# Two adaptive-norm layers with SSD, retention, latent attention and gated feed-forward

A Trainium2 kernel in raw Bass, and a series of changes to it. Each change is traced through the code, then its result is given.

The kernel runs `DEPTH` = 2 layers over 384 tokens kept on chip in `x`. Each layer normalises `x`, scales and shifts it by modulation rows computed from `cond`, runs SSD, retention and latent attention, projects them back into `x`, and then runs a gated feed-forward. The sync engine streams weights through the two slots of `stage` and the two slots of `adas`. The scalar and vector engines split weights and activations into a high and a low part, and the tensor engine multiplies the parts with three matmuls per product into banks of `ps`. Every engine has its own program with a loop over layers, and counting semaphores with per-layer offsets such as `L * NB` or `L * RSTD` are what order them.

## The inputs

The reference program's inputs, by name, type and shape:

~~~text
x_prompt: float32 [1, 128, 1024]
x_sample: float32 [1, 256, 1024]
c: float32 [1, 1024]
state_ssd: float32 [1, 2, 2, 8, 64, 64]
state_ret: float32 [1, 2, 2, 4, 64, 64]
cache_mla_ckv: float32 [1, 2, 128, 128]
cache_mla_krope: float32 [1, 2, 128, 32]
c_ctx: float32 [1024]
w_ada: float32 [2, 1024, 6144]
b_ada: float32 [2, 6144]
norm1_w: float32 [2, 1024]
w_in: float32 [2, 1024, 2736]
ssd_conv_w: float32 [2, 5, 768]
ssd_conv_b: float32 [2, 768]
ssd_dt_bias: float32 [2, 2, 8]
ssd_A_log: float32 [2, 2, 8]
ssd_D: float32 [2, 8]
ssd_norm_w: float32 [2, 512]
ret_decay_logit: float32 [2, 2, 4]
ret_gn_w: float32 [2, 256]
mla_q_norm_w: float32 [2, 256]
mla_w_uq: float32 [2, 256, 384]
mla_kv_norm_w: float32 [2, 128]
mla_w_ukv: float32 [2, 128, 512]
w_out: float32 [2, 1024, 1024]
norm2_w: float32 [2, 1024]
ffn_w1: float32 [2, 1024, 5632]
ffn_w2: float32 [2, 2816, 1024]
final_norm_w: float32 [1024]
~~~

## The kernel

This version passes the check below. Parts that the changes do not touch are left out, as marked.

~~~python
from contextlib import ExitStack
import numpy as np
import concourse.bass as bass
from concourse import mybir
F32 = mybir.dt.float32
F32R = mybir.dt.float32r
ALU = mybir.AluOpType
ACT = mybir.ActivationFunctionType
AX_X = mybir.AxisListType.X
P = 128
D = 1024
KD = D // P
DEPTH = 2
CTX, LAT = 128, 256
T = CTX + LAT
NCH = T // P
EPS = 1e-6
HS, HSG, NS = 8, 4, 64
HR, HM = 4, 4
RANKQ, RANKKV, ROPE, NOPE = 256, 128, 32, 64
DFF = 2816
KF = DFF // P
KH2 = KF // 2
SCALE = float(NOPE + ROPE) ** -0.5
CONVW = 5
PADT = T + 8
CONVT = T + 4
CS = (0, 132, 260)
LATC = CS[1]
BLK = KD * 2 * P
N_WIN, N_WOUT, N_F1, N_F2 = 12, 4, KF, 2 * KD
KW2 = KD // 2
F2BLK = KH2 * P
NB = N_WIN + N_WOUT + N_F1 + N_F2
ADA_TILES = 16
CW = 32
ADA_BESIDE = {1: (0, 1), 2: (2, 3), 3: (4, 5), 4: (6,), 5: (7,)}
def columns(*widths):
    return np.concatenate([[0], np.cumsum(widths)]).tolist()
(C_N1, C_N2, C_CW, C_CB, C_SN, C_GN, C_QN, C_KN, C_DSK, C_DTB, C_ALOG, C_LGB, C_LGC, C_H0S, C_H0R, C_CKV, C_KR,
 C_UQ, C_UKV, SMALLW) = columns(KD, KD, CONVW * 6, 6, 4, 2, 2, 1, 4, 16, 16, 8, 4, 512, 256, P, P, 768, 512)
(K_ID, K_U, K_L, K_SU, K_SL, K_BD, K_ONE, K_PF, K_PB, K_IP, K_IB, K_COS, K_SIN, K_PERM, K_PC, K_EPS, K_BADA, K_FN,
 K_COND, CONSTW) = columns(*[P] * 11, LAT, LAT, NOPE + ROPE, 2, 1, DEPTH * 48, KD, 2 * KD)
U_RQ, U_RK, U_RV, U_MQ, U_CKV, U_KR, U_Z, U_G = 0, 2, 4, 6, 8, 9, 10, 14
KR0 = NOPE
DVE_STEPS = 68
RSTD = 6
ATT = [(c, h) for c in range(NCH) for h in range(HM)]
NATT = len(ATT)
def program(nc, x_d, const_d, small_d, win_d, wdt_d, wout_d, wf1_d, wf2_d, wada_d, y_d, sssd_d, sret_d, ckv_d, kr_d):
    with ExitStack() as ctx:
        def sb(name, shape, dt=F32, stack=ctx):
            return stack.enter_context(nc.sbuf_tensor(name, shape, dt))
        def sem(name):
            return ctx.enter_context(nc.semaphore(name))
# ... lines 56 to 174 left out
        ps = ctx.enter_context(nc.psum_tensor("ps", [P, 8, 512], F32))
# ... lines 176 to 226 left out
        def cc(k, n=P):
            return const[:, k:k + n]
        def sc(k, n=1):
            return small[:, k:k + n]
        def spread(ap, n, shape):
            return ap.unsqueeze(len(shape)).to_broadcast([P, *shape[1:], n])
        def over(ap, n):
            return ap.unsqueeze(1).to_broadcast([ap.shape[0], n, ap.shape[1]])
# ... lines 235 to 238 left out
        STATE_JOBS = ((0, 0), (0, 1), (1, 0), (2, 1))
        block = ctx.enter_context(nc.Block())
        @block.sync
        def _(sp):
            def load_ada(r, k):
                sp.wait_ge(ada_used, r * KD + (k + 1))
                sp.dma_start(adas[:, k % 2, :], wada_d[r * KD + k]).then_inc(ada_in[k % 2], 16)
            def load_w(L, n, j, dst, src):
                sp.wait_ge(w_split, L * NB + n + 1)
                sp.dma_start(dst, src).then_inc(stage_in[j], 16)
            sp.dma_start(const[:], const_d).then_inc(const_in, 16)
            sp.dma_start(x[:], x_d).then_inc(x_in, 16)
            with sp.Fori(0, DEPTH) as L:
                for k in range(2):
                    load_ada(L * 3, k)
                sp.wait_ge(x_ready, L * 24 + 1)
                sp.dma_start(small[:], small_d[L]).then_inc(small_in, 16)
                load_w(L, 0, 0, stage[:, 0, 0:P], wdt_d[L])
                load_w(L, 1, 1, stage[:, 1, :], win_d[L * (N_WIN - 1)])
                for k in range(2, KD):
                    load_ada(L * 3, k)
                for n in range(2, N_WIN):
                    load_w(L, n, n % 2, stage[:, n % 2, :], win_d[L * (N_WIN - 1) + (n - 1)])
                    for k in ADA_BESIDE.get(n - 1, ()):
                        load_ada(L * 3 + 1, k)
                    if n == 8:
                        sp.wait_ge(ssd_state, L * 2 + 1)
                        sp.dma_start(sssd_d[L], sout[:].rearrange("p a b -> p (a b)")).then_inc(stored, 16)
                for i in range(2):
                    load_w(L, N_WIN + i, i, stage[:, i, :], wout_d[L * N_WOUT + i])
                for k in range(KD):
                    load_ada(L * 3 + 2, k)
                sp.wait_ge(ret_state, L * 4 + 2)
                sp.dma_start(sret_d[L], rout[:].rearrange("p a b c -> p (a b c)")).then_inc(stored, 16)
                sp.wait_ge(ck_ready, L * 3 + 3)
                sp.dma_start(ckv_d[L], ck[:, 0:CTX]).then_inc(stored, 16)
                sp.dma_start(kr_d[L], u[KR0:KR0 + ROPE, U_KR, 0:CTX]).then_inc(stored, 16)
                for i in range(2, N_WOUT):
                    load_w(L, N_WIN + i, i % 2, stage[:, i % 2, :], wout_d[L * N_WOUT + i])
                for j in range(2):
                    load_w(L, j + N_WIN + N_WOUT, j, stage[:, j, :], wf1_d[L * N_F1 + j])
                with sp.Fori(1, N_F1 // 2) as i:
                    for j in range(2):
                        load_w(L, i * 2 + (j + N_WIN + N_WOUT), j, stage[:, j, :], wf1_d[L * N_F1 + i * 2 + j])
                with sp.Fori(0, N_F2 // 2) as i:
                    for j in range(2):
                        load_w(L, i * 2 + (j + N_WIN + N_WOUT + N_F1), j, stage[:, j, 0:F2BLK],
                               wf2_d[L * N_F2 + i * 2 + j])
            for half in range(2):
                sp.wait_ge(y_ready, 4 * half + 4)
                sp.dma_start(y_d[:, 4 * half:4 * half + 4, :], sq[:, 4 * half:4 * half + 4, :]).then_inc(stored, 16)
            sp.wait_ge(stored, 16 * (4 * DEPTH + 2))
        @block.tensor
        def _(pe):
            mm, tp = nc.tensor.matmul, nc.tensor.transpose
            def split_mm(out, lhs, rhs, k, n):
                (ah, al), (bh, bl) = lhs, rhs
                mm(out, ah, bh, start=(k == 0), stop=False)
                mm(out, ah, bl, start=False, stop=False)
                return mm(out, al, bh, start=False, stop=(k == n - 1))
            def wtile(j, t):
                return whi[:, j, t * P:(t + 1) * P], wlo[:, j, t * P:(t + 1) * P]
            def hk(k, a=0, b=T):
                return h_hi[:, k, a:b], h_lo[:, k, a:b]
            def w_ready(L, n):
                pe.wait_ge(w_split, L * NB + n + 3)
            def wide_block(L, n, j):
                w_ready(L, n)
                for s in range(2):
                    for k in range(KD):
                        last = split_mm(ps[:, 2 * j + s, 0:T], wtile(j, 2 * k + s), hk(k), k, KD)
                last.then_inc(w_used, 1)
            def ada_block(r, k):
                if k == 0:
                    pe.wait_ge(mod_ready, r + 1)
                pe.wait_ge(ada_in[k % 2], r * 64 + 16 * (k // 2 + 1))
                for j in range(4):
                    last = mm(ps[j * CW:(j + 1) * CW, 4, :], cond[:, k, :], adas[:, k % 2, j * 512:(j + 1) * 512],
                              start=(k == 0), stop=(k == KD - 1))
                last.then_inc(ada_used, 1)
            def ada_turn(r):
                pe.wait_ge(ada_out, r + 1)
                for i in range(4):
                    last = tp(ps[:, 4, i * P:(i + 1) * P], adac[:, i * P:(i + 1) * P], ident)
                last.then_inc(ada_tr, 1)
            def mean_square(first):
                for k in range(KD):
                    pe.wait_ge(sq_ready, first + (k + 1))
                    last = mm(ps[:, 7, 0:T], ones, sq[:, k, :], start=(k == 0), stop=(k == KD - 1))
                last.then_inc(ms_ready, 1)
            pe.sem_inc(w_used, 2)
            pe.sem_inc(ada_used, 2)
            pe.wait_ge(cond_ready, 1)
            with pe.Fori(0, DEPTH) as L:
                mean_square(L * 16)
                for k in range(KD):
                    ada_block(L * 3, k)
                ada_turn(L * 3)
                w_ready(L, 0)
                for k in range(KD):
                    pe.wait_ge(h_ready, L * 16 + k + 1)
                    last = split_mm(ps[0:16, 0, 0:T], (whi[:, 0, k * 16:k * 16 + 16], wlo[:, 0, k * 16:k * 16 + 16]),
                                    hk(k), k, KD)
                last.then_inc(w_used, 1)
                def win_block(n):
                    if n == 2:
                        pe.wait_ge(dt_taken, L + 1)
                    if n >= 3:
                        pe.wait_ge(u_ready, L * (N_WIN - 1) + n - 2)
                    wide_block(L, n, n % 2)
                    for k in ADA_BESIDE.get(n, ()):
                        ada_block(L * 3 + 1, k)
                pe.wait_ge(dt_taken, L + 1)
                win_block(1)
                for c in range(NCH):
                    last = tp(ps[:, 5, c * 16:c * 16 + 16], nt[0:16, 0, c * P:c * P + P], const[0:16, K_ID:K_ID + 16])
                last.then_inc(dt_tr, 1)
                win_block(2)
                win_block(3)
                pe.wait_ge(loga_ready, L * 2 + 2)
                for d in range(2):
                    mm(ps[:, 5, d * 24:d * 24 + 24], tri[d], loga[:, :, d, :], start=True, stop=True)
                    mm(ps[:, 5, 48 + d * 24:72 + d * 24], after[d], loga[:, :, d, :], start=True, stop=True)
                for c, d in STATE_JOBS[2:]:
                    for g in range(2):
                        last = mm(ps[g * 64:g * 64 + 64, 5, 96 + d * 4:100 + d * 4], ones[:, 0:64],
# ... lines 365 to 369 left out
                def turn_values(c, bank):
                    for t in range(4):
                        last = tp(ps[:, bank, t * P:t * P + P], v[:, t, CS[c]:CS[c] + P], ident)
                    last.then_inc(tr_ps, 1)
# ... lines 374 to 382 left out
                for s, (c, d) in enumerate(STATE_JOBS):
                    pe.wait_ge(vte_ready, L * 4 + s + 1)
                    for g in range(2):
                        last = mm(ps[g * 64:g * 64 + 64, 6 + s // 2, d * 256:d * 256 + 256],
                                  bt[:, c, g * 64:g * 64 + 64], vte[s][:, g * 256:g * 256 + 256], start=True, stop=True)
                    last.then_inc(st_ps, 1)
                ada_turn(L * 3 + 1)
                pe.wait_ge(ssd_state, L * 2 + 2)
                for c in range(NCH):
                    for g in range(2):
                        q = 2 * c + g
                        rows = slice(g * 64, g * 64 + 64)
                        if q:
# ... lines 396 to 457 left out
                pe.wait_ge(ret_state, L * 4 + 4)
                pe.wait_ge(rstd_ready, L * RSTD + 3)
                for c in range(NCH):
                    if c:
# ... lines 462 to 535 left out
                pe.wait_ge(vm_ready, L * 4 + 4)
                def wout_tile(half, m, bank):
                    n = N_WIN + 2 * half + m // 4
                    if m % 4 == 0:
                        w_ready(L, n)
                    for k in range(KW2):
                        last = split_mm(ps[:, bank, 0:T], wtile(n % 2, (m % 4) * KW2 + k), hk(half * KW2 + k), k, KW2)
                    last.then_inc(w_used if m % 4 == 3 else wo_ps, 1)
                def keys(c):
                    return (0, 1) if c == 0 else (CTX, 3)
# ... lines 546 to 580 left out
                pe.wait_ge(mix_ready, L * KD + KD)
                for m in range(KD):
                    if m >= 4:
                        pe.wait_ge(x_ready, L * 24 + 6 + m)
                    wout_tile(1, m, m % 4)
                mean_square(L * 16 + KD)
                with pe.Fori(0, N_F1 // 2) as i:
                    pe.wait_ge(h_ready, L * 16 + 2 * KD)
                    for j in range(2):
                        pe.wait_ge(hid_ready, L * N_F1 + i * 2 + (j + 1))
                        wide_block(L, i * 2 + (j + N_WIN + N_WOUT), j)
                with pe.Fori(0, KD // 2) as i:
                    pe.wait_ge(hid_lo_ready, L * KF + KF)
                    for m in range(2):
# ... lines 595 to 603 left out
        def _(act):
            f = nc.scalar.activation
            def split_hi(L, n, j, width=BLK):
                act.wait_ge(w_used, L * NB + n + 1)
                act.wait_ge(stage_in[j], in_stage(L, n))
                f(whi[:, j, 0:width], stage[:, j, 0:width], ACT.Copy).then_inc(w_hi, 1)
            def in_stage(L, n):
                if isinstance(n, tuple):
                    i, k = n
                    return L * (16 * NB // 2) + i * 16 + 16 * (k // 2 + 1)
                return L * (16 * NB // 2) + 16 * (n // 2 + 1)
            def split_hi_at(L, i, k, j, width=BLK):
                act.wait_ge(w_used, L * NB + i * 2 + (k + 1))
                act.wait_ge(stage_in[j], in_stage(L, (i, k)))
                f(whi[:, j, 0:width], stage[:, j, 0:width], ACT.Copy).then_inc(w_hi, 1)
            def rstd(val, src, width, inv):
                act.wait_ge(ms_ready, val)
                act.wait_ge(rstd_ready, val)
                y = ny[:, 0:width, :]
                f(y, src, ACT.Ln, bias=eps, scale=inv).then_inc(ln_ready, 1)
                act.wait_ge(ln_ready, val)
                f(y, y, ACT.Exp, scale=-0.5).then_inc(y0_ready, 1)
            def squares(L, half):
                for k in range(KD):
                    act.wait_ge(x_ready, L * 24 + (k + 2 + KD if half else 1))
                    f(sq[:, k, :], x[:, k, :], ACT.Square).then_inc(sq_ready, 1)
            def modulate(L, half):
                a, b = (8, 0) if half == 0 else (32, 24)
                act.wait_ge(fact1 if half == 0 else fact2, L * 2 + 2)
                def high(k):
                    act.wait_ge(h_whole, L * 32 + half * 16 + 2 * k + 2)
                    f(h_hi[:, k, :], sq[:, k, :], ACT.Copy).then_inc(h_hi_ready, 1)
                for k in range(KD):
                    act.wait_ge(xn_ready, L * 16 + (half * KD + k + 1))
                    for s, (t0, t1) in enumerate(((0, CTX), (CTX, T))):
                        f(sq[:, k, t0:t1], sq[:, k, t0:t1], ACT.Identity, bias=modl[:, b + k, s:s + 1],
                          scale=modl[:, a + k, s:s + 1]).then_inc(h_whole, 1)
                    if k:
                        high(k - 1)
                high(KD - 1)
            def ffn_tile(L, i, j, width):
                act.wait_ge(w_used, L * NB + i * 2 + (j + N_WIN + N_WOUT + 3))
                act.wait_ge(hid_ready, L * N_F1 + i * 2 + (j + 1))
                f(ny[:, j, :], ps[:, 2 * j, 0:T], ACT.Silu).then_inc(silu_ready, 1)
                split_hi_at(L, i, N_WIN + N_WOUT + j + 2, j, width)
                act.wait_ge(hid_ready, L * N_F1 + i * 2 + (j + 3))
                f(hid_hi[:, bass.ds(i * 2 + j, 1), :], nt[:, j:j + 1, :], ACT.Copy).then_inc(hid_hi_ready, 1)
            def mix_high(L, k, src):
                if k < 6:
                    act.wait_ge(mix_src, L * 6 + k + 1)
                f(h_hi[:, k, :], src, ACT.Copy).then_inc(mix_hi, 1)
            def use_exp_and_ln():
                nc.scalar.preload_act_table_set("natural_log_exp_and_others")
            act.wait_ge(const_in, 16)
            act.wait_ge(zeroed, 2)
            f(cond[:, :, 0:2], cc(K_COND, 2 * KD).rearrange("p (k s) -> p k s", s=2), ACT.Silu).then_inc(cond_ready, 1)
            with act.Fori(0, DEPTH) as L:
                use_exp_and_ln()
                squares(L, 0)
                split_hi(L, 0, 0, P)
                split_hi(L, 1, 1)
                rstd(L * RSTD + 1, ps[:, 7:8, 0:T], 1, 1.0 / D)
                modulate(L, 0)
                def silu_channels(t):
                    act.wait_ge(conv_ready, L * 6 + t + 1)
                    f(v[:, t, :], v[:, t, :], ACT.Silu, bias=sc(C_CB + t)).then_inc(v_ready, 1)
                def win_out(n):
                    act.wait_ge(w_used, L * NB + n + 3)
                    if n:
                        b = 2 * (n % 2)
                        if n <= 3:
                            f(upad[:, 2 * n - 2:2 * n, 2:2 + CTX], ps[:, b:b + 2, 0:CTX], ACT.Copy)
                            last = f(upad[:, 2 * n - 2:2 * n, LATC + 2:LATC + 2 + LAT], ps[:, b:b + 2, CTX:T], ACT.Copy)
                        elif n == 8:
                            f(u[:, U_CKV, :], ps[:, b, 0:T], ACT.Copy)
                            last = f(u[:, U_KR, :], ps[:, b + 1, 0:T], ACT.Copy)
                        else:
                            last = f(u[:, 2 * n - 8:2 * n - 6, :], ps[:, b:b + 2, 0:T], ACT.Copy)
                        last.then_inc(u_ready, 1)
                    split_hi(L, n + 2, n % 2)
# ... lines 684 to 690 left out
                act.wait_ge(cum_ps, L + 1)
                f(cum[:].rearrange("p d c h -> p (d c h)"), ps[:, 5, 0:48], ACT.Copy).then_inc(cum_ready, 1)
                f(tedt[:].rearrange("p d c h -> p (d c h)"), ps[:, 5, 48:96], ACT.Exp).then_inc(cum_ready, 1)
                f(cd[:].rearrange("p d h -> p (d h)"), ps[:, 5, 96:104], ACT.Exp).then_inc(cum_ready, 1)
                for t in range(6):
                    silu_channels(t)
                use_exp_and_ln()
                win_out(4)
                for c in range(2):
                    act.wait_ge(tr_ps, L * 4 + c + 1)
                    f(xt[:, c, :], ps[:, 6 + c, :], ACT.Copy).then_inc(tr_ready, 1)
                act.wait_ge(tr_ps, L * 4 + 3)
                f(bt[:].rearrange("p c n -> p (c n)"), ps[:, 5, P:P + T], ACT.Copy).then_inc(tr_ready, 1)
                act.wait_ge(tr_ps, L * 4 + 4)
                f(xt[:, 2, :], ps[:, 6, :], ACT.Copy).then_inc(tr_ready, 1)
                win_out(5)
                for c in range(NCH):
# ... lines 708 to 715 left out
                        act.wait_ge(seg_ready, L * 6 + q + 1)
                        w = ew[:].rearrange("p d h i -> p (d h i)")
                        f(w, w, ACT.Exp).then_inc(e_ready, 1)
                        win_out(6 + q)
                act.wait_ge(u_ready, L * (N_WIN - 1) + N_WIN - 1)
                f(u[:, U_Z:U_Z + 6, :], u[:, U_Z:U_Z + 6, :], ACT.Silu).then_inc(gates_ready, 1)
                use_exp_and_ln()
                act.wait_ge(ssd_gated, L * 2 + 2)
                f(gsq[:], u[:, U_Z:U_Z + 4, :], ACT.Square).then_inc(gsq_ready, 1)
                for c in range(NCH):
                    act.wait_ge(kv_ps, L * 3 + c + 1)
                    f(kvt[:, c, :], ps[:, 5 + c, :], ACT.Copy).then_inc(kv_ready, 1)
                rstd(L * RSTD + 2, ps[:, 0:1, 0:T], 1, 1.0 / (HS * 64))
                act.wait_ge(w_used, L * NB + N_WIN + 2)
# ... lines 730 to 744 left out
                act.wait_ge(mix_ready, L * KD + 6)
                f(ck[:, P:2 * P], sc(C_CKV, P), ACT.Copy).then_inc(ck_ready, 1)
                f(kr[rrow, 0:CTX], u[rrow, U_KR, 0:CTX], ACT.Copy).then_inc(kr_ready, 1)
                f(kr[rrow, CTX:2 * P], small[rrow, C_KR:C_KR + P], ACT.Copy).then_inc(kr_ready, 1)
                act.wait_ge(rstd_ready, L * RSTD + 4)
                f(nt[:], u[:, U_MQ:U_MQ + 2, :], ACT.Square).then_inc(gsq_ready, 1)
                rstd(L * RSTD + 4, ps[:, 7:8, 0:T], 1, 1.0 / RANKQ)
                act.wait_ge(rstd_ready, L * RSTD + 5)
                f(nt[:, 0, :], u[:, U_CKV, :], ACT.Square).then_inc(gsq_ready, 1)
                rstd(L * RSTD + 5, ps[:, 7:8, 0:T], 1, 1.0 / RANKKV)
                for h in range(HM):
                    act.wait_ge(q_ps, L * HM + h + 1)
                    f(qh[0:96, h, :], ps[0:96, 2 + h % 2, 0:T], ACT.Copy).then_inc(q_taken, 1)
                for h in range(HM):
                    act.wait_ge(k_ps, L * HM + h + 1)
                    f(kh[0:64, h, :], ps[0:64, h % 2, 0:512], ACT.Copy).then_inc(k_ready, 1)
                for i in range(NATT + 2):
                    if i < NATT:
# ... lines 763 to 768 left out
                    if i >= 2:
# ... lines 770 to 772 left out
                        if a >= 2:
                            act.wait_ge(my_ps, L * NATT + a - 1)
                        f(pt[:, a % 2, 0:nk * P], ps[:, 2 + a % 2, 0:nk * P], ACT.Copy).then_inc(pt_ready, 1)
                    if i == 8:
                        split_hi(L, N_WIN + 2, 0)
# ... lines 778 to 782 left out
                for n in range(N_WIN + 2, N_WIN + N_WOUT):
                    split_hi(L, n + 2, n % 2)
                act.wait_ge(stored, L * 64 + 64)
                squares(L, 1)
                rstd(L * RSTD + 6, ps[:, 7:8, 0:T], 1, 1.0 / D)
                modulate(L, 1)
                nc.scalar.preload_act_table(ACT.Silu)
                with act.Fori(0, N_F1 // 2 - 1) as i:
                    for j in range(2):
                        ffn_tile(L, i, j, BLK)
                for j in range(2):
                    ffn_tile(L, N_F1 // 2 - 1, j, F2BLK)
                with act.Fori(0, N_F2 // 2 - 1) as i:
# ... lines 796 to 798 left out
            for k in range(KD):
                f(sq[:, k, :], x[:, k, :], ACT.Square).then_inc(sq_ready, 1)
            rstd(RSTD * DEPTH + 1, ps[:, 7:8, 0:T], 1, 1.0 / D)
        @block.vector
        def _(dve):
            steps = [0]
            tt, ts, stt = nc.vector.tensor_tensor, nc.vector.tensor_scalar, nc.vector.scalar_tensor_tensor
            def step(L, ins):
                steps[0] += 1
                ins.then_inc(dve_step, 1)
                dve.wait_ge(dve_step, (0 if L is None else L * DVE_STEPS) + steps[0])
            def split_lo(L, n, j, width=BLK):
                if isinstance(n, tuple):
                    dve.wait_ge(w_hi, L * NB + n[0] * 2 + (n[1] + 1))
                else:
                    dve.wait_ge(w_hi, L * NB + (n + 1))
                tt(wlo[:, j, 0:width], stage[:, j, 0:width], whi[:, j, 0:width].bitcast(F32), ALU.subtract)\
                    .then_inc(w_split, 1)
            def ada_rows(r):
                dve.wait_ge(ada_used, r * KD + KD + 2)
                nc.vector.tensor_copy(adac[:], ps[:, 4, :]).then_inc(ada_out, 1)
            def ada_mod(r):
                dve.wait_ge(ada_tr, r + 1)
                for s in range(2):
                    last = tt(mod[:, bass.ds(r * ADA_TILES, ADA_TILES), s].rearrange("p (j i) -> p j i", j=4),
                              ps[:, 4, :].rearrange("p (i j w) -> p j i w", i=4, j=4)[:, :, :, s],
                              const[:, bass.ds(r * ADA_TILES + K_BADA, ADA_TILES)].rearrange("p (j i) -> p j i", j=4),
                              ALU.add)
                last.then_inc(mod_ready, 1)
            def rstd(L, val, src, width, inv):
                n, y, t = nv[:, 0:width, :], ny[:, 0:width, :], nt[:, 0:width, :]
                dve.wait_ge(ln_ready, val)
                ts(n, src, -0.5 * inv, -0.5 * EPS, ALU.mult, ALU.add)
                dve.wait_ge(y0_ready, val)
                step(L, tt(t, y, y, ALU.mult))
                step(L, tt(t, t, n, ALU.mult))
                stt(n, t, 1.5, y, ALU.add, ALU.mult).then_inc(rstd_ready, 1)
                dve.wait_ge(rstd_ready, val + 1)
            def normed(L, half):
                for k in range(KD):
                    tt(sq[:, k, :], x[:, k, :], nv[:, 0, :], ALU.mult).then_inc(xn_ready, 1)
                for k in range(KD):
                    dve.wait_ge(h_hi_ready, L * 16 + (half * KD + k + 1))
                    tt(h_lo[:, k, :], sq[:, k, :], h_hi[:, k, :].bitcast(F32), ALU.subtract).then_inc(h_ready, 1)
            def mix_low(L, k, src):
                dve.wait_ge(mix_hi, L * KD + k + 1)
                tt(h_lo[:, k, :], src, h_hi[:, k, :].bitcast(F32), ALU.subtract).then_inc(mix_ready, 1)
            def residual(L, bank, m, gate):
                for s, (t0, t1) in enumerate(((0, CTX), (CTX, T))):
                    xm = x[:, m:m + 1, t0:t1] if isinstance(m, int) else x[:, bass.ds(m, 1), t0:t1]
                    gm = modl[:, gate + m, s:s + 1] if isinstance(m, int) else modl[:, bass.ds(m + gate, 1), s]
                    last = stt(xm, ps[:, bank:bank + 1, t0:t1], gm, xm, ALU.mult, ALU.add)
                last.then_inc(x_ready, 1)
            def wout_residual(L, half, m, bank):
                if m % 4 == 3:
                    dve.wait_ge(w_used, L * NB + N_WIN + 2 * half + m // 4 + 3)
                else:
                    dve.wait_ge(wo_ps, L * 12 + half * 6 + m // 4 * 3 + m % 4 + 1)
                residual(L, bank, m, 16)
            def gates_and_shift(L):
                dve.wait_ge(mod_ready, L * 3 + 3)
                nc.vector.tensor_copy(modl[:, 16:24, :], mod[:, base(L, 16), :]).then_inc(gate1_ready, 1)
                nc.vector.tensor_copy(modl[:, 24:32, :], mod[:, base(L, 24), :]).then_inc(fact2, 1)
                dve.wait_ge(gate1_ready, L + 1)
            def base(L, k):
                return bass.ds(L * 48 + k, 8)
# ... lines 865 to 867 left out
            dve.wait_ge(x_in, 16)
            dve.sem_inc(x_ready, 1)
            dve.sem_inc(mod_ready, 1)
            dve.sem_inc(rstd_ready, 1)
            dve.sem_inc(w_split, 2)
            dve.sem_inc(hid_ready, 2)
            with dve.Fori(0, DEPTH) as L:
                ada_rows(L * 3)
                ada_mod(L * 3)
                dve.wait_ge(small_in, L * 16 + 16)
                dve.wait_ge(mod_ready, L * 3 + 2)
                nc.vector.tensor_copy(modl[:, 0:8, :], mod[:, base(L, 0), :]).then_inc(fact1, 1)
                stt(modl[:, 8:16, :], mod[:, base(L, 8), :], 1.0, spread(sc(C_N1, KD), 2, [P, KD]), ALU.add, ALU.mult)\
                    .then_inc(fact1, 1)
                split_lo(L, 0, 0, P)
# ... lines 883 to 890 left out
                step(L, tt(spx[:, 0:48].rearrange("p (c n) -> p c n", c=NCH),
                           ps[:, 5, 0:48].rearrange("p (c n) -> p c n", c=NCH), over(sc(C_DTB, 16), NCH), ALU.add))
                stt(spp[:], spx[:], -1.0, spx[:], ALU.mult, ALU.max).then_inc(abs_ready, 1)
                split_lo(L, 3, 1)
                dve.wait_ge(exps_ready, L * 2 + 2)
# ... lines 896 to 905 left out
                stt(loga[:].rearrange("p c d h -> p c (d h)"), dts[:, 0:48].rearrange("p (c n) -> p c n", c=NCH), -1.0,
                    over(expa[:], NCH), ALU.mult, ALU.mult).then_inc(loga_ready, 1)
                ts(lg[:], dts[:, 48:60], -1.0, None, ALU.mult).then_inc(loga_ready, 1)
                for t in range(0, 6, 2):
                    dve.wait_ge(u_ready, L * (N_WIN - 1) + t // 2 + 1)
                    if t:
                        split_lo(L, t // 2 + 3, (t // 2 + 1) % 2)
                    for w in range(CONVW):
                        for a in (t, t + 1):
                            xin, wc = upad[:, a, w:w + CONVT], sc(C_CW + w * 6 + a)
                            if w == 0:
                                ins = ts(v[:, a, :], xin, wc, None, ALU.mult)
                            else:
                                ins = stt(v[:, a, :], xin, wc, v[:, a, :], ALU.mult, ALU.add)
                            if w == CONVW - 1:
                                ins.then_inc(conv_ready, 1)
                            elif a == t + 1:
                                step(L, ins)
                dve.wait_ge(cum_ready, L * 3 + 3)
                for d in range(2):
                    tt(tedt[:, d], tedt[:, d], dts[:, 0:48].rearrange("p (c d h) -> p d c h", c=NCH, d=2)[:, d],
                       ALU.mult).then_inc(tedt_ready, 1)
                split_lo(L, 6, 0)
                h4 = "p (d h n) -> p (d h) n"
                tt(hs[:].rearrange("p d (h n) -> p (d h) n", h=HSG), sc(C_H0S, 512).rearrange(h4, d=2, h=HSG),
                   spread(cd[:].rearrange("p d h -> p (d h)"), 64, [P, 2 * HSG]), ALU.mult).then_inc(hs_decayed, 1)
                split_lo(L, 7, 1)
                ada_rows(L * 3 + 1)
                dve.wait_ge(st_ps, L * 4 + 2)
                nc.vector.tensor_copy(sout[:].rearrange("p d n -> p (d n)"), ps[:, 6, :]).then_inc(ssd_state, 1)
                dve.wait_ge(st_ps, L * 4 + 4)
                dve.wait_ge(hs_decayed, L + 1)
                hf = hs[:].rearrange("p d n -> p (d n)")
                tt(hf, hf, ps[:, 7, :], ALU.add).then_inc(ssd_state, 1)
                ada_mod(L * 3 + 1)
                def skip(c):
                    dve.wait_ge(y_ps, L * 6 + 2 * c + 2)
                    for m in range(4):
                        vin = v[:, m, CS[c]:CS[c] + P]
                        last = stt(vin, vin, sc(C_DSK + m), ps[:, 4, m * P:m * P + P], ALU.mult, ALU.add)
                    last.then_inc(ssd_y, 1)
# ... lines 947 to 981 left out
                for m in range(4):
                    z = u[:, U_Z + m, :]
                    stt(z, z, sc(C_SN + m), nv[:, 0, :], ALU.mult, ALU.mult).then_inc(mix_src, 1)
                for m in range(4):
                    mix_low(L, m, u[:, U_Z + m, :])
# ... lines 987 to 989 left out
                step(L, last)
                tt(rm[:].rearrange("p o m i -> p (o m) i"), rmt[:, 0], rmt[:, 1], ALU.add).then_inc(rmat_ready, 1)
                ts(ter[:], ter[:], 0.125, None, ALU.mult).then_inc(rmat_ready, 1)
                for s, (c, d) in enumerate(STATE_JOBS):
                    dve.wait_ge(rst_ps, L * 4 + s + 1)
# ... lines 995 to 1020 left out
                for m in range(2):
                    q = u[:, U_MQ + m, :]
                    stt(q, q, sc(C_QN + m), nv[:, 0, :], ALU.mult, ALU.mult).then_inc(qn_ready, 1)
                dve.wait_ge(qn_ready, L * 2 + 2)
                rstd(L, L * RSTD + 5, ps[:, 7:8, 0:T], 1, 1.0 / RANKKV)
# ... lines 1026 to 1034 left out
                step(L, tt(kr[rrow, 256:512], u[rrow, U_KR, CTX:T], cos, ALU.mult))
                tt(kr[rrow, 256:512], kr[rrow, 256:512], rt[rrow, 0, :], ALU.add).then_inc(kr_ready, 1)
                dve.wait_ge(kr_ready, L * 3 + 3)
                nc.vector.tensor_copy(kh[rrow, :, :], over(kr[rrow, :], HM)).then_inc(kh_rope, 1)
                for hp in range(2):
# ... lines 1040 to 1044 left out
                    step(L, tt(q, q, over(cos, 2), ALU.mult))
                    tt(q, q, rt[rrow], ALU.add).then_inc(q_ready, 1)
                ada_mod(L * 3 + 2)
                for kt in range(4):
                    dve.wait_ge(vm_ps, L * 4 + kt + 1)
                    nc.vector.tensor_copy(vm[:, kt, :], ps[:, 2 if kt % 2 else 7, 0:256]).then_inc(vm_ready, 1)
                for i in range(NATT + 1):
                    if i < NATT:
                        nk = 1 if ATT[i][0] == 0 else 3
                        dve.wait_ge(s_ps, L * NATT + i + 1)
                        step(L, nc.vector.reduce_max(att[:, 0, i:i + 1], ps[:, i % 2, 0:nk * P], AX_X))
                        ts(att[:, 1, i:i + 1], att[:, 0, i:i + 1], -SCALE, None, ALU.mult).then_inc(max_ready, 1)
                    if i >= 1:
                        a = i - 1
# ... lines 1059 to 1061 left out
                        w = pr[:, a % 2, 0:nk * P]
                        ts(w, w, att[:, 3, a:a + 1], None, ALU.mult).then_inc(p_ready, 1)
                    if 0 <= i - 4 < KD:
                        wout_residual(L, 0, i - 4, 7 if i % 2 == 0 else 4)
# ... lines 1066 to 1074 left out
                for m in range(KD):
                    wout_residual(L, 1, m, m % 4)
                    if m % 4 == 3:
                        split_lo(L, N_WIN + 4 + m // 4, m // 4)
                rstd(L, L * RSTD + 6, ps[:, 7:8, 0:T], 1, 1.0 / D)
                normed(L, 1)
                def ffn_tile(i, j, width):
                    dve.wait_ge(silu_ready, L * N_F1 + i * 2 + (j + 1))
                    tt(nt[:, j, :], ny[:, j, :], ps[:, 2 * j + 1, 0:T], ALU.mult).then_inc(hid_ready, 1)
                    split_lo(L, (i, N_WIN + N_WOUT + j + 2), j, width)
                    dve.wait_ge(hid_hi_ready, L * N_F1 + i * 2 + (j + 1))
                    hk = bass.ds(i * 2 + j, 1)
                    tt(hid_lo[:, hk, :], nt[:, j:j + 1, :], hid_hi[:, hk, :].bitcast(F32), ALU.subtract)\
                        .then_inc(hid_lo_ready, 1)
# ... lines 1089 to 1093 left out
                def ffn_out(i, m, more):
                    for j in range(2):
                        k = 2 * m + j + N_WIN + N_WOUT + N_F1
                        if m == 0 or more:
                            dve.wait_ge(w_hi, L * NB + i * 4 + (k + 3))
                            tt(wlo[:, j, 0:F2BLK], stage[:, j, 0:F2BLK], whi[:, j, 0:F2BLK].bitcast(F32),
                               ALU.subtract).then_inc(w_split, 1)
                    dve.wait_ge(w_used, L * NB + i * 4 + (2 * m + 1 + N_WIN + N_WOUT + N_F1 + 3))
                    residual(L, m, i * 2 + m, 40)
# ... lines 1103 to 1110 left out
            for k in range(KD):
                stt(sq[:, k, :], x[:, k, :], cc(K_FN + k, 1), nv[:, 0, :], ALU.mult, ALU.mult).then_inc(y_ready, 1)
        @block.gpsimd
        def _(pool):
# ... lines 1115 to 1177 left out
OUTS = [(P, KD, T), (DEPTH, P, 512), (DEPTH, P, 256), (DEPTH, P, CTX), (DEPTH, ROPE, CTX)]
def kernel(x_prompt, x_sample, c, state_ssd, state_ret, cache_mla_ckv, cache_mla_krope, c_ctx, w_ada, b_ada, norm1_w,
# ... lines 1180 to 1186 left out
    def tiles(a):
        a = arr(a)
        return np.moveaxis(a.reshape(*a.shape[:-1], -1, P), -1, -2)
    def blocks(a, width):
        a = arr(a)
        k, m = a.shape[1] // P, a.shape[2] // width
        return a.reshape(n, k, P, m, width).transpose(0, 3, 2, 1, 4).reshape(n, m, P, k * width)
    def everywhere(a):
        a = arr(a).reshape(n, 1, -1)
        return np.broadcast_to(a, (n, P, a.shape[2]))
    def by_rows(a):
        a = np.moveaxis(arr(a).reshape(n, -1, arr(a).shape[-1] // 2, 2), 1, 2)
        a = np.moveaxis(a, 3, 1).reshape(n, 2, -1)
        return np.repeat(a, 64, axis=1)
# ... lines 1201 to 1229 left out
    for name, a in dict(x=xt, const=const, small=small, win=win, wdt=wdt, wout=wout, wf1=wf1, wf2=wf2,
# ... lines 1231 to 1233 left out
        args.append(nc.dram_tensor(f"{name}_dram", a.shape, mybir.dt.from_np(a.dtype), kind="ExternalInput").ap())
    for i, shape in enumerate(OUTS):
        args.append(nc.dram_tensor(f"out_{i}_dram", shape, F32, kind="ExternalOutput").ap())
# ... lines 1237 to 1246 left out
~~~

## The check

Each version is built for the chip and then run in the instruction-level simulator with its race detector on. The run must end, and the outputs must be finite and agree with the reference within bounds. A version can fail by a data race (a PSUM bank conflict among them), a semaphore race, a deadlock, NaN or inf, wrong values, a read of memory that it has not written, or a refusal by the build. The simulator fills memory that was never written with NaN and refuses most reads of bytes that still belong to an earlier tile.

## Change 1, to the kernel above

~~~diff
--- before.py
+++ after.py
@@ -43,7 +43,7 @@
  K_COND, CONSTW) = columns(*[P] * 11, LAT, LAT, NOPE + ROPE, 2, 1, DEPTH * 48, KD, 2 * KD)
 U_RQ, U_RK, U_RV, U_MQ, U_CKV, U_KR, U_Z, U_G = 0, 2, 4, 6, 8, 9, 10, 14
 KR0 = NOPE
-DVE_STEPS = 68
+DVE_STEPS = 74
 RSTD = 6
 ATT = [(c, h) for c in range(NCH) for h in range(HM)]
 NATT = len(ATT)
@@ -638,9 +638,8 @@
                     for s, (t0, t1) in enumerate(((0, CTX), (CTX, T))):
                         f(sq[:, k, t0:t1], sq[:, k, t0:t1], ACT.Identity, bias=modl[:, b + k, s:s + 1],
                           scale=modl[:, a + k, s:s + 1]).then_inc(h_whole, 1)
-                    if k:
-                        high(k - 1)
-                high(KD - 1)
+                    act.wait_ge(h_whole, L * 32 + half * 16 + 2 * k + 2)
+                    f(h_hi[:, k, :], sq[:, k, :], ACT.Copy).then_inc(h_hi_ready, 1)
             def ffn_tile(L, i, j, width):
                 act.wait_ge(w_used, L * NB + i * 2 + (j + N_WIN + N_WOUT + 3))
                 act.wait_ge(hid_ready, L * N_F1 + i * 2 + (j + 1))
@@ -658,7 +657,6 @@
             act.wait_ge(zeroed, 2)
             f(cond[:, :, 0:2], cc(K_COND, 2 * KD).rearrange("p (k s) -> p k s", s=2), ACT.Silu).then_inc(cond_ready, 1)
             with act.Fori(0, DEPTH) as L:
-                use_exp_and_ln()
                 squares(L, 0)
                 split_hi(L, 0, 0, P)
                 split_hi(L, 1, 1)
@@ -694,7 +692,6 @@
                 f(cd[:].rearrange("p d h -> p (d h)"), ps[:, 5, 96:104], ACT.Exp).then_inc(cum_ready, 1)
                 for t in range(6):
                     silu_channels(t)
-                use_exp_and_ln()
                 win_out(4)
                 for c in range(2):
                     act.wait_ge(tr_ps, L * 4 + c + 1)
@@ -719,7 +716,6 @@
                         win_out(6 + q)
                 act.wait_ge(u_ready, L * (N_WIN - 1) + N_WIN - 1)
                 f(u[:, U_Z:U_Z + 6, :], u[:, U_Z:U_Z + 6, :], ACT.Silu).then_inc(gates_ready, 1)
-                use_exp_and_ln()
                 act.wait_ge(ssd_gated, L * 2 + 2)
                 f(gsq[:], u[:, U_Z:U_Z + 4, :], ACT.Square).then_inc(gsq_ready, 1)
                 for c in range(NCH):
@@ -786,7 +782,6 @@
                 squares(L, 1)
                 rstd(L * RSTD + 6, ps[:, 7:8, 0:T], 1, 1.0 / D)
                 modulate(L, 1)
-                nc.scalar.preload_act_table(ACT.Silu)
                 with act.Fori(0, N_F1 // 2 - 1) as i:
                     for j in range(2):
                         ffn_tile(L, i, j, BLK)
@@ -828,11 +823,12 @@
             def rstd(L, val, src, width, inv):
                 n, y, t = nv[:, 0:width, :], ny[:, 0:width, :], nt[:, 0:width, :]
                 dve.wait_ge(ln_ready, val)
-                ts(n, src, -0.5 * inv, -0.5 * EPS, ALU.mult, ALU.add)
+                ts(n, src, inv, EPS, ALU.mult, ALU.add)
                 dve.wait_ge(y0_ready, val)
                 step(L, tt(t, y, y, ALU.mult))
                 step(L, tt(t, t, n, ALU.mult))
-                stt(n, t, 1.5, y, ALU.add, ALU.mult).then_inc(rstd_ready, 1)
+                step(L, ts(t, t, -0.5, 1.5, ALU.mult, ALU.add))
+                tt(n, y, t, ALU.mult).then_inc(rstd_ready, 1)
                 dve.wait_ge(rstd_ready, val + 1)
             def normed(L, half):
                 for k in range(KD):
~~~

The change drops the scalar engine's table preloads, copies each `h_hi` tile directly after its two `Identity` writes, splits the last step of the vector engine's `rstd` in two, and raises `DVE_STEPS` to 74. Two things are to be checked: whether `DVE_STEPS` equals the number of `step` calls in one layer, and whether every `Ln`, `Exp` and `Silu` runs with a table set that holds it.

The layer's last vector `rstd` has `val` = `L * RSTD + 6` and ends on `dve.wait_ge(rstd_ready, val + 1)`. `rstd_ready` starts at 1 and each call adds 1, so a layer makes six calls. Each body held two `step` calls and now holds three. The passing kernel's 68 plus 6 is 74, so layer 1's waits count from the right base. The result is `y` times (1.5 - 0.5·`n`·`y`²), the former Newton step, and the added `step` orders `t` before `tt(n, y, t, ALU.mult)`.

The removed preloads carry no `then_inc`, so no count moves. The Trainium skill, "ScalarE: Activation LUTs", says that a back-end pass puts a table load before every activation that needs one. `Ln`, `Exp` and `Silu` therefore each find their set, at the price of load time only.

In `modulate`, `h_whole` rises twice per tile, 16 per half and 32 per layer. The wait for `2 * k + 2` covers both `Identity` writes of tile `k` before its copy, and `h_hi_ready` still rises for tiles 0 to 7 in order.

Verdict: it passes the check.

Result: the version passed the check.

## Change 2, on top of change 1

~~~diff
--- before.py
+++ after.py
@@ -638,8 +638,9 @@
                     for s, (t0, t1) in enumerate(((0, CTX), (CTX, T))):
                         f(sq[:, k, t0:t1], sq[:, k, t0:t1], ACT.Identity, bias=modl[:, b + k, s:s + 1],
                           scale=modl[:, a + k, s:s + 1]).then_inc(h_whole, 1)
-                    act.wait_ge(h_whole, L * 32 + half * 16 + 2 * k + 2)
-                    f(h_hi[:, k, :], sq[:, k, :], ACT.Copy).then_inc(h_hi_ready, 1)
+                    if k:
+                        high(k - 1)
+                high(KD - 1)
             def ffn_tile(L, i, j, width):
                 act.wait_ge(w_used, L * NB + i * 2 + (j + N_WIN + N_WOUT + 3))
                 act.wait_ge(hid_ready, L * N_F1 + i * 2 + (j + 1))
~~~

The change makes `modulate` copy tile `k - 1` to `h_hi` through `high` after tile `k`'s `Identity` writes, with a final `high(KD - 1)`, in place of the direct copy. Two things are to be checked: whether the `h_whole` wait in `high` covers both `Identity` writes of the tile it copies, and whether `h_hi_ready` rises once per tile in the order that `normed` expects.

`h_whole` rises once per `Identity` write, twice per tile, 16 per half and 32 per layer. `high(k - 1)` evaluates its wait as `L * 32 + half * 16 + 2 * k`, and tile `k - 1`'s writes are numbers `2 * k - 1` and `2 * k` of that half. Tile `k`'s own writes are already issued by then, but the Trainium skill, "PSUM — Partial Sum Buffer", calls the scalar queue a strict FIFO, so the first `2 * k` increments belong to tiles 0 to `k - 1`. The wait covers the tile that is copied. The last call, `high(KD - 1)`, waits for all 16.

The calls run `high(0)` at `k` = 1 through `high(6)` at `k` = 7, then `high(7)`: eight increments of `h_hi_ready` per half in tile order. `normed` waits for `L * 16 + (half * KD + k + 1)` before reading `sq[:, k, :]` and `h_hi[:, k, :]`, which is that tile's number. Copying one tile late closes no circle, because `normed` raises `xn_ready` for all eight tiles before its first wait on `h_hi_ready`.

Verdict: it passes the check.

Result: the version passed the check.

## Change 3, on top of change 2

~~~diff
--- before.py
+++ after.py
@@ -34,7 +34,6 @@
 NB = N_WIN + N_WOUT + N_F1 + N_F2
 ADA_TILES = 16
 CW = 32
-ADA_BESIDE = {1: (0, 1), 2: (2, 3), 3: (4, 5), 4: (6,), 5: (7,)}
 def columns(*widths):
     return np.concatenate([[0], np.cumsum(widths)]).tolist()
 (C_N1, C_N2, C_CW, C_CB, C_SN, C_GN, C_QN, C_KN, C_DSK, C_DTB, C_ALOG, C_LGB, C_LGC, C_H0S, C_H0R, C_CKV, C_KR,
@@ -248,19 +247,20 @@
                 sp.dma_start(dst, src).then_inc(stage_in[j], 16)
             sp.dma_start(const[:], const_d).then_inc(const_in, 16)
             sp.dma_start(x[:], x_d).then_inc(x_in, 16)
+            for k in range(KD):
+                load_ada(0, k)
             with sp.Fori(0, DEPTH) as L:
-                for k in range(2):
-                    load_ada(L * 3, k)
                 sp.wait_ge(x_ready, L * 24 + 1)
                 sp.dma_start(small[:], small_d[L]).then_inc(small_in, 16)
                 load_w(L, 0, 0, stage[:, 0, 0:P], wdt_d[L])
                 load_w(L, 1, 1, stage[:, 1, :], win_d[L * (N_WIN - 1)])
-                for k in range(2, KD):
-                    load_ada(L * 3, k)
+                for k in range(4):
+                    load_ada(L * 3 + 1, k)
                 for n in range(2, N_WIN):
                     load_w(L, n, n % 2, stage[:, n % 2, :], win_d[L * (N_WIN - 1) + (n - 1)])
-                    for k in ADA_BESIDE.get(n - 1, ()):
-                        load_ada(L * 3 + 1, k)
+                    if n <= 3:
+                        for k in range(2 * n, 2 * n + 2):
+                            load_ada(L * 3 + 1, k)
                     if n == 8:
                         sp.wait_ge(ssd_state, L * 2 + 1)
                         sp.dma_start(sssd_d[L], sout[:].rearrange("p a b -> p (a b)")).then_inc(stored, 16)
@@ -277,6 +277,9 @@
                     load_w(L, N_WIN + i, i % 2, stage[:, i % 2, :], wout_d[L * N_WOUT + i])
                 for j in range(2):
                     load_w(L, j + N_WIN + N_WOUT, j, stage[:, j, :], wf1_d[L * N_F1 + j])
+                with sp.Fori(0, 1 - L):
+                    for k in range(KD):
+                        load_ada(3, k)
                 with sp.Fori(1, N_F1 // 2) as i:
                     for j in range(2):
                         load_w(L, i * 2 + (j + N_WIN + N_WOUT), j, stage[:, j, :], wf1_d[L * N_F1 + i * 2 + j])
@@ -329,11 +332,13 @@
             pe.sem_inc(w_used, 2)
             pe.sem_inc(ada_used, 2)
             pe.wait_ge(cond_ready, 1)
+            for k in range(KD):
+                ada_block(0, k)
+            ada_turn(0)
             with pe.Fori(0, DEPTH) as L:
                 mean_square(L * 16)
-                for k in range(KD):
-                    ada_block(L * 3, k)
-                ada_turn(L * 3)
+                for k in range(4):
+                    ada_block(L * 3 + 1, k)
                 w_ready(L, 0)
                 for k in range(KD):
                     pe.wait_ge(h_ready, L * 16 + k + 1)
@@ -346,15 +351,18 @@
                     if n >= 3:
                         pe.wait_ge(u_ready, L * (N_WIN - 1) + n - 2)
                     wide_block(L, n, n % 2)
-                    for k in ADA_BESIDE.get(n, ()):
-                        ada_block(L * 3 + 1, k)
+                win_block(1)
+                ada_block(L * 3 + 1, 4)
                 pe.wait_ge(dt_taken, L + 1)
-                win_block(1)
+                ada_block(L * 3 + 1, 5)
                 for c in range(NCH):
                     last = tp(ps[:, 5, c * 16:c * 16 + 16], nt[0:16, 0, c * P:c * P + P], const[0:16, K_ID:K_ID + 16])
                 last.then_inc(dt_tr, 1)
                 win_block(2)
+                ada_block(L * 3 + 1, 6)
+                ada_block(L * 3 + 1, 7)
                 win_block(3)
+                ada_turn(L * 3 + 1)
                 pe.wait_ge(loga_ready, L * 2 + 2)
                 for d in range(2):
                     mm(ps[:, 5, d * 24:d * 24 + 24], tri[d], loga[:, :, d, :], start=True, stop=True)
@@ -386,7 +394,6 @@
                         last = mm(ps[g * 64:g * 64 + 64, 6 + s // 2, d * 256:d * 256 + 256],
                                   bt[:, c, g * 64:g * 64 + 64], vte[s][:, g * 256:g * 256 + 256], start=True, stop=True)
                     last.then_inc(st_ps, 1)
-                ada_turn(L * 3 + 1)
                 pe.wait_ge(ssd_state, L * 2 + 2)
                 for c in range(NCH):
                     for g in range(2):
@@ -584,6 +591,10 @@
                         pe.wait_ge(x_ready, L * 24 + 6 + m)
                     wout_tile(1, m, m % 4)
                 mean_square(L * 16 + KD)
+                with pe.Fori(0, 1 - L):
+                    for k in range(KD):
+                        ada_block(3, k)
+                    ada_turn(3)
                 with pe.Fori(0, N_F1 // 2) as i:
                     pe.wait_ge(h_ready, L * 16 + 2 * KD)
                     for j in range(2):
@@ -652,8 +663,6 @@
                 if k < 6:
                     act.wait_ge(mix_src, L * 6 + k + 1)
                 f(h_hi[:, k, :], src, ACT.Copy).then_inc(mix_hi, 1)
-            def use_exp_and_ln():
-                nc.scalar.preload_act_table_set("natural_log_exp_and_others")
             act.wait_ge(const_in, 16)
             act.wait_ge(zeroed, 2)
             f(cond[:, :, 0:2], cc(K_COND, 2 * KD).rearrange("p (k s) -> p k s", s=2), ACT.Silu).then_inc(cond_ready, 1)
@@ -868,9 +877,9 @@
             dve.sem_inc(rstd_ready, 1)
             dve.sem_inc(w_split, 2)
             dve.sem_inc(hid_ready, 2)
+            ada_rows(0)
+            ada_mod(0)
             with dve.Fori(0, DEPTH) as L:
-                ada_rows(L * 3)
-                ada_mod(L * 3)
                 dve.wait_ge(small_in, L * 16 + 16)
                 dve.wait_ge(mod_ready, L * 3 + 2)
                 nc.vector.tensor_copy(modl[:, 0:8, :], mod[:, base(L, 0), :]).then_inc(fact1, 1)
@@ -907,6 +916,8 @@
                     dve.wait_ge(u_ready, L * (N_WIN - 1) + t // 2 + 1)
                     if t:
                         split_lo(L, t // 2 + 3, (t // 2 + 1) % 2)
+                    if t == 4:
+                        ada_rows(L * 3 + 1)
                     for w in range(CONVW):
                         for a in (t, t + 1):
                             xin, wc = upad[:, a, w:w + CONVT], sc(C_CW + w * 6 + a)
@@ -918,6 +929,7 @@
                                 ins.then_inc(conv_ready, 1)
                             elif a == t + 1:
                                 step(L, ins)
+                ada_mod(L * 3 + 1)
                 dve.wait_ge(cum_ready, L * 3 + 3)
                 for d in range(2):
                     tt(tedt[:, d], tedt[:, d], dts[:, 0:48].rearrange("p (c d h) -> p d c h", c=NCH, d=2)[:, d],
~~~

The change computes round 0's modulation before the layer loop, round 1's earlier in each layer and round 3's beside layer 0's feed-forward, and deletes `ADA_BESIDE` and `use_exp_and_ln`. Two things are to be checked: whether the vector engine runs `ada_rows` and `ada_mod` exactly once for every round that the tensor engine turns, and whether `ada_out` and `mod_ready` match the round number at each wait.

The vector engine keeps `ada_rows(L * 3 + 1)` after `split_lo(L, 7, 1)` and `ada_mod(L * 3 + 1)` after the `hs` sum; the diff adds the same pair at `t == 4` and behind the convolution. The tensor engine turns round 1 once. The removed `ada_rows(L * 3)` and `ada_mod(L * 3)` served round 3 in layer 1, and only round 0's calls replace them. Round 1 is copied twice, and round 3 loses its copy.

In layer 0 `ada_out` is 1 after round 0, 2 at `t == 4` and 3 after the second copy; `mod_ready` runs one ahead too. `ada_turn` for round 2 awaits `r + 1` = 3, already reached. Round 2's `ada_rows` awaits `ada_used` of 26, raised by the eighth `ada_block`. From there nothing orders the four transposes into `ps[:, 4, ...]` against `tensor_copy(adac[:], ps[:, 4, :])`.

Two engines on one bank and quadrant at the same time collide on the chip. Round 3's fault comes later, beside layer 0's feed-forward.

Verdict: it fails with a data race.

Result: the version failed with a data race.

~~~text
PsumBankConflict: PSUM bank conflict (core 0): DVE READ(ps) and the earlier PE WRITE(ps) both use PSUM bank 4, partitions 0-31, and nothing orders them: the earlier instruction is PE instruction #924 and engine DVE is only synchronized with PE instructions through #911. Two engines may not access one 2048-byte PSUM bank within the same 32-partition quadrant at the same time, reads included and whether or not their bytes overlap (here partitions 0-127 on PE and 0-127 on DVE): the bank is one single-ported RAM per partition and the hardware does not arbitrate. On trn2 the NEFF runs to completion and NRT reports TRAINIUM_NC_ERROR_TYPE_PSUM_COLLISION (NRT_EXEC_COMPLETED_WITH_ERR, code 1004), a colliding read can return corrupted data and a colliding Activation or DVE write is mostly dropped; measured for every pairing of a PE write, an Activation read or write and a DVE read or write in one block, clean across quadrants and across banks. Order the two with a semaphore wait, or put them on different banks. (neuron-cc's scheduler fences such pairs, in a pass concourse does not run; Tile serializes the accesses to each PSUM bank.)
[cut]
~~~

## Change 4, on top of change 2

~~~diff
--- before.py
+++ after.py
@@ -652,8 +652,6 @@
                 if k < 6:
                     act.wait_ge(mix_src, L * 6 + k + 1)
                 f(h_hi[:, k, :], src, ACT.Copy).then_inc(mix_hi, 1)
-            def use_exp_and_ln():
-                nc.scalar.preload_act_table_set("natural_log_exp_and_others")
             act.wait_ge(const_in, 16)
             act.wait_ge(zeroed, 2)
             f(cond[:, :, 0:2], cc(K_COND, 2 * KD).rearrange("p (k s) -> p k s", s=2), ACT.Silu).then_inc(cond_ready, 1)
@@ -918,6 +916,7 @@
                                 ins.then_inc(conv_ready, 1)
                             elif a == t + 1:
                                 step(L, ins)
+                ada_mod(L * 3 + 1)
                 dve.wait_ge(cum_ready, L * 3 + 3)
                 for d in range(2):
                     tt(tedt[:, d], tedt[:, d], dts[:, 0:48].rearrange("p (c d h) -> p d c h", c=NCH, d=2)[:, d],
@@ -927,14 +926,12 @@
                 tt(hs[:].rearrange("p d (h n) -> p (d h) n", h=HSG), sc(C_H0S, 512).rearrange(h4, d=2, h=HSG),
                    spread(cd[:].rearrange("p d h -> p (d h)"), 64, [P, 2 * HSG]), ALU.mult).then_inc(hs_decayed, 1)
                 split_lo(L, 7, 1)
-                ada_rows(L * 3 + 1)
                 dve.wait_ge(st_ps, L * 4 + 2)
                 nc.vector.tensor_copy(sout[:].rearrange("p d n -> p (d n)"), ps[:, 6, :]).then_inc(ssd_state, 1)
                 dve.wait_ge(st_ps, L * 4 + 4)
                 dve.wait_ge(hs_decayed, L + 1)
                 hf = hs[:].rearrange("p d n -> p (d n)")
                 tt(hf, hf, ps[:, 7, :], ALU.add).then_inc(ssd_state, 1)
-                ada_mod(L * 3 + 1)
                 def skip(c):
                     dve.wait_ge(y_ps, L * 6 + 2 * c + 2)
                     for m in range(4):
@@ -1075,6 +1072,9 @@
                         split_lo(L, N_WIN + 4 + m // 4, m // 4)
                 rstd(L, L * RSTD + 6, ps[:, 7:8, 0:T], 1, 1.0 / D)
                 normed(L, 1)
+                with dve.Fori(0, 1 - L):
+                    ada_rows(3)
+                    ada_mod(3)
                 def ffn_tile(i, j, width):
                     dve.wait_ge(silu_ready, L * N_F1 + i * 2 + (j + 1))
                     tt(nt[:, j, :], ny[:, j, :], ps[:, 2 * j + 1, 0:T], ALU.mult).then_inc(hid_ready, 1)
~~~

The change deletes `use_exp_and_ln`, moves `ada_mod(L * 3 + 1)` to just after the convolution, removes `ada_rows(L * 3 + 1)`, and adds `ada_rows(3)` and `ada_mod(3)` under a loop over `1 - L`. Two things are to be checked: whether `ada_out` reaches the count that `ada_turn(L * 3 + 1)` awaits, and whether `ada_tr` can reach `ada_mod(L * 3 + 1)`'s count at its new place.

`ada_out` rises only in `ada_rows`. In layer 0 `ada_rows(0)` brings it to 1, and `ada_turn(1)` awaits 2. With `ada_rows(1)` removed, the next rows are round 2's, whose first `ada_block` awaits `mod_ready` of 3. That count starts at 1, gets 1 from `ada_mod(0)`, and needs `ada_mod(1)` for the third. So `ada_out` stays at 1.

`ada_mod(1)` now follows the convolution and awaits `ada_tr` of 2, while `ada_turn(0)` has given 1. Before `ada_turn(1)` the tensor engine issues the state matmuls, each behind `pe.wait_ge(vte_ready, L * 4 + s + 1)`. Their operand `bt` is a plain copy and `sout` takes the product unscaled, so the `tedt` weights enter through `vte`. The vector lines that finish `tedt` and raise `tedt_ready` stand behind the parked `ada_mod(1)`.

The circle is closed: vector awaits `ada_tr`, tensor awaits `vte_ready`, and `vte` awaits `tedt`. A further fault lies later: `ada_rows(3)` in layer 0 awaits `ada_used` of 34, and layer 0's rounds give 26.

Verdict: it deadlocks.

Result: the version deadlocked.

~~~text
DeadlockException: Deadlock detected!
simulate(): machine quiescent with 14 timeline(s) still parked — deadlock:
  Core 0: PL waits for DVE, DVE waits for PE, PE waits for PL.
  The program has branches, so an instruction said to be still to come may never run.
  Core 0: PL is stuck at I-4830 (FusedRegOps, just before kernel.py:1119): tedt_ready (Sem140) is 0 and must be >= 2. DVE I-3661 (TensorTensor, kernel.py:922) would add 1, but comes 6 instructions after I-4805, where DVE is stuck; 1 more instruction would add to it.
  Core 0: DVE is stuck at I-4805 (FusedRegOps, just before kernel.py:817): ada_tr (Sem112) is 1 and must be >= 2. PE I-664 (Matmult, kernel.py:322) adds 1 on each pass of its loop, and PE is stuck in that loop at I-1073; 2 more instructions would add to it.
[cut]
~~~
